# A change to a kernel

A Trainium2 kernel in Tile. Each change is traced through the code before it is run; then its result is given, and at the end why.

## The inputs

From the reference program:

~~~python
D_MODEL = 1024
BATCH = 1
SEQ = 256
DEPTH = 2
MEM_LEN = 256
LRU_WIDTH = D_MODEL // 2
LRU_BLOCKS = 8
LRU_BLOCK_DIM = LRU_WIDTH // LRU_BLOCKS
LRU_CONV = 4
LRU_C = 8.0
NSA_HEADS = 8
NSA_KV_HEADS = 2
HEAD_DIM = 64
CMP_LEN = 32
CMP_STRIDE = 16
CMP_HIDDEN = 128
SEL_BLOCK = 64
SEL_TOP = 16
WINDOW = 512
NSA_QBLOCK = 64
ROPE_THETA = 500000.0
ROT_DIM = HEAD_DIM // 4
SC_WIDTH = D_MODEL
SC_CONV = 3
XA_HEADS = 4
XA_HEAD_DIM = D_MODEL // XA_HEADS
N_GROUPS = 4
EXPERTS_PER_GROUP = 4
N_EXPERTS = N_GROUPS * EXPERTS_PER_GROUP
TOP_K = 2
D_EXPERT = D_MODEL // 2
EPS = 1e-6
NEG = -1e30
FORCE = 1e9
N_EVEN = (DEPTH + 1) // 2
N_ODD = DEPTH // 2
MIX_WIDTH = LRU_WIDTH + NSA_HEADS * HEAD_DIM
EVEN_SPLITS = (LRU_WIDTH, LRU_WIDTH, NSA_HEADS * HEAD_DIM) + (NSA_KV_HEADS * HEAD_DIM,) * 6 + (NSA_HEADS * 3,)
EVEN_PROJ = int(sum(EVEN_SPLITS))
EVEN_OFFSETS = tuple(int(o) for o in np.cumsum(EVEN_SPLITS)[:-1])
kernel_name = 'hybrid_rglru_nsa_shortconv_hmoe'
~~~

The reference program's inputs, by name, type and shape:

~~~text
x: float32 [1, 256, 1024]
mem: float32 [1, 256, 1024]
positions: int32 [1, 256]
norm_mix: float32 [2, 1024]
norm_xattn: float32 [2, 1024]
norm_mem: float32 [2, 1024]
norm_ffn: float32 [2, 1024]
norm_final: float32 [1024]
even_w_in: float32 [1, 1024, 2328]
even_w_out: float32 [1, 1024, 1024]
lru_conv_w: float32 [1, 4, 512]
lru_conv_b: float32 [1, 512]
lru_w_r: float32 [1, 8, 64, 64]
lru_b_r: float32 [1, 512]
lru_w_i: float32 [1, 8, 64, 64]
lru_b_i: float32 [1, 512]
lru_lambda: float32 [1, 512]
nsa_cmp_pos_k: float32 [1, 32, 64]
nsa_cmp_w1_k: float32 [1, 2048, 128]
nsa_cmp_w2_k: float32 [1, 128, 64]
nsa_cmp_pos_v: float32 [1, 32, 64]
nsa_cmp_w1_v: float32 [1, 2048, 128]
nsa_cmp_w2_v: float32 [1, 128, 64]
odd_w_in: float32 [1, 1024, 3072]
odd_conv_w: float32 [1, 3, 1024]
odd_w_out: float32 [1, 1024, 1024]
xa_wq: float32 [2, 1024, 1024]
xa_wk: float32 [2, 1024, 1024]
xa_wv: float32 [2, 1024, 1024]
xa_wo: float32 [2, 1024, 1024]
moe_w_group: float32 [2, 1024, 4]
moe_b_group: float32 [2, 4]
moe_w_expert: float32 [2, 1024, 16]
moe_b_expert: float32 [2, 16]
moe_w_gate: float32 [2, 16, 1024, 512]
moe_w_up: float32 [2, 16, 1024, 512]
moe_w_down: float32 [2, 16, 512, 1024]
~~~

## The kernel

This version passes the check below. Parts that the changes do not touch are left out, as marked.

~~~python
from contextlib import ExitStack, nullcontext
import numpy as np
import concourse.bass as bass
import concourse.tile as tile
from concourse import mybir
from concourse._compat import with_exitstack
F32 = mybir.dt.float32
F32R = mybir.dt.float32r
BF16 = mybir.dt.bfloat16
I32 = mybir.dt.int32
AF = mybir.ActivationFunctionType
ALU = mybir.AluOpType
AX = mybir.AxisListType
PSUM = bass.MemoryType.PSUM
D = 1024
T = 256
TT = 2
J = 8
NEG = -1e30
EPS = 1e-6
NE = 16
DE = 512
CAP = 64
NX = 7
C_GELU = 0.7978845608028654
A_GELU = 0.044715
def bits(v, n):
    m, e = np.frexp(v)
    return float(np.ldexp(np.floor(np.ldexp(m, n)), int(e) - n))
def pieces(v, n, count):
    out = []
    for _ in range(count - 1):
        p = bits(v, n)
        out.append(p)
        v -= p
    out.append(float(np.float32(v)))
    return out
TWO_PI = pieces(6.283185307179586476925286766559, 10, 5)
INV_FREQ = [float(v) for v in (500000.0 ** (-np.arange(8) / 8.0)).astype(np.float32)]
@with_exitstack
def hybrid_trunk_kernel(ctx: ExitStack, tc: tile.TileContext, x, mem, positions, norm_mix, norm_xattn,
# ... lines 42 to 47 left out
    V, S, P, G = nc.vector, nc.scalar, nc.tensor, nc.gpsimd
    const = ctx.enter_context(tc.tile_pool(name="const", bufs=1))
    act8 = ctx.enter_context(tc.tile_pool(name="act8", bufs=4))
    kvp = ctx.enter_context(tc.tile_pool(name="kvp", bufs=1))
    spl = ctx.enter_context(tc.tile_pool(name="spl", bufs=3))
    sm = ctx.enter_context(tc.tile_pool(name="sm", bufs=2))
    wpool = ctx.enter_context(tc.tile_pool(name="wpool", bufs=6))
    psum = {t: ctx.enter_context(tc.tile_pool(name="ps" + t, bufs=n, space=PSUM))
            for t, n in (("A", 3), ("B", 2), ("C", 2), ("O", 1))}
    mctx = ExitStack()
    mix = mctx.enter_context(tc.tile_pool(name="mix", bufs=1))
    def bank(tag, name="ps"):
        return psum[tag].tile([128, 512], F32, tag=tag, name=name + tag)
    def busy(w, src, n):
        ps = bank("O", "busy")
        for _ in range(n):
            P.matmul(ps[:, 0:src.free_size()], w, src, start=True, stop=True)
    def b8(name, dt=F32):
        return act8.tile([128, 2048], dt, tag="b8", name=name)
    def x8(shape, name, dt=F32):
        return extra.tile(shape, dt, tag="x", name=name)
    def first(n=4000):
        return tc.high_priority(offset=n)
    ones_b = const.tile([128, 128], BF16, name="ones_b")
    V.memset(ones_b, 1.0)
    busy(ones_b, ones_b[:, None, :].to_broadcast([128, 4, 128]), 16)
    h = const.tile([128, TT, D], F32, name="h")
    for tt in range(TT):
        nc.sync.dma_start(h[:, tt, :], x[0, tt * 128:(tt + 1) * 128, :])
    jp = mix.tile([128, 128], I32, name="jp")
    G.iota(jp, pattern=[[1, 128]], base=0, channel_multiplier=-1)
    ident = const.tile([128, 128], F32, name="ident")
    V.tensor_scalar(ident, jp, 0.0, None, op0=ALU.is_equal)
    ident_b = mix.tile([128, 128], BF16, name="ident_b")
    V.tensor_copy(ident_b, ident)
    caus_b = mix.tile([128, 128], BF16, name="caus_b")
    V.tensor_scalar(caus_b, jp, 0.0, NEG, op0=ALU.is_gt, op1=ALU.mult)
    upper_b = const.tile([128, 128], BF16, name="upper_b")
    V.tensor_scalar(upper_b, jp, 0.0, None, op0=ALU.is_gt)
    iota64 = const.tile([128, CAP], F32, name="iota64")
    G.iota(iota64, pattern=[[1, CAP]], base=1, channel_multiplier=0, allow_small_or_imprecise_dtypes=True)
    earlier = const.tile([128, 4, 4], F32, name="earlier")
    G.iota(earlier, pattern=[[1, 4], [-1, 4]], base=0, channel_multiplier=0, allow_small_or_imprecise_dtypes=True)
    V.tensor_scalar(earlier, earlier, 0.0, None, op0=ALU.is_gt)
    cm_i = mix.tile([128, TT, 15], F32, name="cm_i")
    G.iota(cm_i, pattern=[[128, TT], [-16, 15]], base=-31, channel_multiplier=1,
           allow_small_or_imprecise_dtypes=True)
    cm01 = mix.tile([128, TT, 15], F32, name="cm01")
    V.tensor_scalar(cm01, cm_i, 0.0, None, op0=ALU.is_ge)
    cmneg = mix.tile([128, TT, 15], F32, name="cmneg")
    V.tensor_scalar(cmneg, cm_i, 0.0, NEG, op0=ALU.is_lt, op1=ALU.mult)
    two_id = const.tile([128, 20], F32, name="two_id")
    V.tensor_add(two_id, ident[:, 0:20], ident[:, 64:84])
    mhalf = const.tile([128, 2], F32, name="mhalf")
    V.memset(mhalf, -0.5)
    gains = {}
    def load_gain(nm, src, l):
        t = const.tile([128, J], F32, name=f"{nm}{l}")
        nc.sync.dma_start(t, src[l].rearrange("(p j) -> p j", j=J))
        gains[nm, l] = t
    rows = mix.tile([88, 128], F32, name="rows")
# ... lines 109 to 122 left out
    def load_router(l):
        t = const.tile([128, J, 20], F32, name=f"wr{l}")
        nc.sync.dma_start(t[:, :, 0:4], moe_w_group[l].rearrange("(p j) e -> p j e", j=J))
        nc.sync.dma_start(t[:, :, 4:20], moe_w_expert[l].rearrange("(p j) e -> p j e", j=J))
        wr.append(t)
        b = const.tile([128, 20], F32, name=f"rb{l}")
        nc.sync.dma_start(b[:, 0:4], moe_b_group[l:l + 1, :].broadcast_to([128, 4]))
        nc.sync.dma_start(b[:, 4:20], moe_b_expert[l:l + 1, :].broadcast_to([128, 16]))
        rb.append(b)
        G.tensor_mul(t, t, gains["ffn", l][:, :, None].to_broadcast([128, J, 20]))
    def square_sum(src, acc, eng):
        junk = (sm if eng == "S" else mix).tile([128, 512], BF16, name="junk" + eng, tag="junk" + eng, bufs=1)
        if eng == "S":
            S.activation(junk, src, AF.Square, accum_out=acc)
        else:
            V.scalar_tensor_tensor(junk, src, 1.0, src, op0=ALU.mult, op1=ALU.mult, accum_out=acc)
    def sumsq(src, engs="SV"):
        ss = sm.tile([128, 2, TT], F32, name="ss")
        for tt in range(TT):
            for half in range(2):
                square_sum(src[:, tt, half * 512:(half + 1) * 512], ss[:, half, tt:tt + 1], engs[half])
        return ss
    ss_of_h = []
    def h_add(tt, half, ps, ss=None):
        hs = h[:, tt, half * 512:(half + 1) * 512]
        V.tensor_add(hs, hs, ps)
        if ss is not None:
            square_sum(hs, ss[:, half, tt:tt + 1], "S")
    def new_ss():
        ss = sm.tile([128, 2, TT], F32, name="ss2")
        ss_of_h.append(ss)
        return ss
    def rstd_of(ss):
        ms = sm.tile([128, TT], F32, name="ms")
        V.tensor_add(ms, ss[:, 0, :], ss[:, 1, :])
        V.tensor_scalar(ms, ms, 1.0 / D, EPS, op0=ALU.mult, op1=ALU.add)
        rs = sm.tile([128, TT], F32, name="rs")
        G.tensor_tensor(rs, ms, mhalf, op=ALU.pow)
        return rs
    def norm_T(src, ss, g, name, xs, tags="BC"):
        rs = rstd_of(ss)
        V.tensor_scalar(xs[:, 0, :], src[:, 0, :], rs[:, 0:1], None, op0=ALU.mult)
# ... lines 165 to 179 left out
    def wtile(shape, name="w"):
        return wpool.tile(shape, F32, tag="w", name=name)
    def load_cols(w2d, c0, n, jlo, jn):
        t = wtile([128, jn, n])
        nc.sync.dma_start(t, w2d.rearrange("(p j) n -> p j n", j=J)[:, jlo:jlo + jn, c0:c0 + n])
        return t
    def load_blk(w2d, c0, n, klo, kn):
        t = wtile([128, kn, n])
        nc.sync.dma_start(t, w2d.rearrange("(k p) n -> p k n", p=128)[:, klo:klo + kn, c0:c0 + n])
        return t
    def split(t):
        a, n = t.shape[1], t.shape[2]
        hi = spl.tile([128, a, n], F32R, tag="hi", name="hi")
        lo = spl.tile([128, a, n], F32R, tag="lo", name="lo")
        S.copy(hi, t)
        V.tensor_sub(lo, t, hi.bitcast(F32))
        return hi, lo
    def unit_splits(t):
        n = t.shape[2]
        per = 1024 // n
        out = []
        for s0 in range(0, t.shape[1], per):
            hi, lo = split(t[:, s0:s0 + per, :])
            out += [(hi[:, jj], lo[:, jj]) for jj in range(per)]
        return out
    def proj_T(loads, xh, xl, ps):
        for load, k0 in loads:
            parts = unit_splits(load())
            for tt in range(TT):
                sl = slice(tt * 128, (tt + 1) * 128)
                for jj, (hi, lo) in enumerate(parts):
                    k = k0 + jj
                    P.matmul(ps[tt], xh[:, k, sl], hi, start=(k == 0), stop=False)
                    P.matmul(ps[tt], xh[:, k, sl], lo, start=False, stop=False)
                    P.matmul(ps[tt], xl[:, k, sl], hi, start=False, stop=(k == J - 1))
            yield
    def proj_F(loads, xh, xl, ps):
        for load, k0 in loads:
# ... lines 218 to 237 left out
            yield
    def col_loads(w2d, c0, n=512):
        if n == 256:
            return [(lambda: load_cols(w2d, c0, n, 0, 8), 0)]
        return [(lambda j0=j0: load_cols(w2d, c0, n, j0, 4), j0) for j0 in (0, 4)]
    def blk_loads(w2d, c0):
        return [(lambda k0=k0: load_blk(w2d, c0, 512, k0, 4), k0) for k0 in (0, 4)]
    def gen_F(w2d, c0, n, xh, xl, use):
        ps = [bank("A", "F").rearrange("p (f t) -> p f t", f=2) for _ in range(n // 256)]
        for last, _ in enumerate(proj_F(col_loads(w2d, c0, n), xh, xl, ps)):
            if last == (0 if n == 256 else 1):
                for i, b in enumerate(ps):
                    use(i, b)
            yield
    def gen_T(loads, xh, xl, use):
        ps = [bank("A", "T") for _ in range(TT)]
        for last, _ in enumerate(proj_T(loads, xh, xl, ps)):
            if last == 1:
                for tt in range(TT):
                    use(tt, ps[tt])
            yield
    def run(gen, n=10 ** 6):
        for _ in range(n):
            if next(gen, 0) == 0:
                return
    kv_tiles = {}
    def gen_kv(l):
        m = kvp.tile([128, 2048], F32, tag="VM", name=f"mem{l}").rearrange("p (t d) -> p t d", t=TT)
        for tt in range(TT):
# ... lines 267 to 269 left out
        KT = kvp.tile([128, J, T], F32, tag="KT", name="KT")
        for half in range(2):
            def use(i, b):
                S.copy(KT[:, half * 4 + 2 * i:half * 4 + 2 * i + 2, :], b)
            yield from gen_F(xa_wk[l], half * 512, 512, mh, ml, use)
        VM = kvp.tile([128, TT, D], F32, tag="VM", name="VM")
        kv_tiles[l] = KT, VM
        for half in range(2):
            def use(tt, b):
                S.copy(VM[:, tt, half * 512:(half + 1) * 512], b)
            yield from gen_T(col_loads(xa_wv[l], half * 512), mh, ml, use)
    def out_proj(loads_of, xh, xl):
        ss = new_ss()
        for half in range(2):
            def use(tt, b):
                h_add(tt, half, b, ss)
            run(gen_T(loads_of(half), xh, xl, use))
    def cross_attn(l, kv, n_before, n_mid):
# ... lines 288 to 292 left out
            def use(i, b):
                S.copy(qT[:, half * 4 + 2 * i:half * 4 + 2 * i + 2, :], b)
            run(gen_F(xa_wq[l], half * 512, 512, xh, xl, use))
        run(kv, n_mid)
        KT, VM = kv_tiles[l]
        Pt = x8([128, TT, 4, T], "Pt")
        PT = x8([128, 2, 4, T], "PT")
        scale = 1.0 / 16.0
        units = [(tt, hp) for tt in range(TT) for hp in range(2)]
        sco = {}
        def score(u):
            tt, hp = units[u]
            s = sco[u] = bank("B", "s").rearrange("p (h m) -> p h m", h=2)
            for hh in range(2):
                hd = 2 * hp + hh
                for k in range(2):
                    P.matmul(s[:, hh, :], qT[:, 2 * hd + k, tt * 128:(tt + 1) * 128], KT[:, 2 * hd + k, :],
                             start=(k == 0), stop=(k == 1))
        with first():
            score(0)
            score(1)
            for u, (tt, hp) in enumerate(units):
                s = sco.pop(u)
                mx = sm.tile([128, 2], F32, name="xmx")
                V.tensor_reduce(mx, s, axis=AX.X, op=ALU.max)
                nm = sm.tile([128, 2], F32, name="xnm")
                V.tensor_scalar(nm, mx, -scale, None, op0=ALU.mult)
                su = sm.tile([128, 2], F32, name="xsu")
# ... lines 321 to 323 left out
                rc = sm.tile([128, 2], F32, name="xrc")
# ... lines 325 to 347 left out
    def route(mp, l, hT, rs, between):
        lg_ps = bank("C", "lg")[:, 0:T]
        lgT = mp.tile([128, T], F32, name="lgT", tag="s2", bufs=3)
# ... lines 351 to 360 left out
        for tt in range(TT):
            P.matmul(lp[:, tt, :], lgT[:, tt * 128:(tt + 1) * 128], two_id, start=True, stop=True)
        busy(ident, lgT, 8)
        def small(name, *shape):
            return sm.tile([128] + list(shape), F32, name=name, bufs=1)
        NG = 5 * TT
        lo = small("lo", NG, 4)
        for tt in range(TT):
# ... lines 369 to 371 left out
        scratch = mp.tile([128, 512], F32, name="scratch", tag="s2", bufs=3)
        above, ties = (scratch[:, i * 160:(i + 1) * 160].rearrange("p (g e f) -> p g e f", e=4, f=4) for i in (0, 1))
        V.tensor_tensor(ties, a, b, op=ALU.is_equal)
        V.tensor_mul(ties, ties, earlier[:, None, :, :].to_broadcast([128, NG, 4, 4]))
        V.tensor_tensor(above, a, b, op=ALU.is_gt)
        V.tensor_add(above, above, ties)
        rank = small("rank", NG, 4)
        V.tensor_reduce(rank, above, axis=AX.X, op=ALU.add)
        one, s12 = small("one", NG, 4), small("s12", NG, 4)
        V.tensor_scalar(one, rank, 0.0, None, op0=ALU.is_equal)
        V.tensor_scalar(s12, rank, 1.0, None, op0=ALU.is_le)
        def experts(x):
            return x.rearrange("p (t g) e -> p t g e", t=TT)[:, :, 1:5, :]
        def group_of(x):
            return x.rearrange("p (t g) e -> p t g e", t=TT)[:, :, 0, :]
        shape = [128, TT, 4, 4]
        gsel = group_of(one)[:, :, :, None].to_broadcast(shape)
        selb = sm.tile([128, TT, NE], BF16, name="selb", bufs=1)
# ... lines 390 to 396 left out
        posm = small("posm", TT, NE)
        V.scalar_tensor_tensor(posm, cps[:, 0:2, :], 1.0, selb, op0=ALU.add, op1=ALU.mult)
        m1, m2 = small("m1", NG), small("m2", NG)
        V.tensor_reduce(m1, lo, axis=AX.X, op=ALU.max)
# ... lines 401 to 407 left out
        V.tensor_reduce(m2, second, axis=AX.X, op=ALU.add)
        gs = small("gs", TT)
        V.tensor_reduce(gs, gx, axis=AX.X, op=ALU.add)
# ... lines 411 to 414 left out
        V.tensor_scalar(wa, m2, 1.0, None, op0=ALU.add)
# ... lines 416 to 422 left out
        G.tensor_add(two, two, first_w)
        gate = small("gate", TT, NE)
        G.tensor_tensor(gate.rearrange("p t (g e) -> p t g e", g=4), experts(two), gsel, op=ALU.mult)
        cmax = small("cmax", 1)
        V.tensor_reduce(cmax, cps[:, 2, :], axis=AX.X, op=ALU.max)
        over = sm.tile([128, 1], I32, name="over", bufs=1)
        V.tensor_scalar(over, cmax, float(-CAP), None, op0=ALU.add)
        return gate, posm, over
    def dispatch(mp, l, xs, gate, posm, e0, n):
        Pm = mp.tile([128, TT, n, CAP], F32R, name="Pm", tag="s2", bufs=3)
        PG = mp.tile([128, TT, n, CAP], F32, name="PG", tag="s2", bufs=3)
        for tt in range(TT):
            V.tensor_tensor(Pm[:, tt], iota64[:, None, :].to_broadcast([128, n, CAP]),
                            posm[:, tt, e0:e0 + n, None].to_broadcast([128, n, CAP]), op=ALU.is_equal)
            G.tensor_tensor(PG[:, tt], Pm[:, tt].bitcast(F32),
                            gate[:, tt, e0:e0 + n, None].to_broadcast([128, n, CAP]), op=ALU.mult)
        N = n * CAP
        Xg = [mp.tile([128, J, 128], F32, name="XgT", tag="XgT", bufs=2) for _ in range(n // 2)]
        per = 512 // N
        def gather(lo, hi):
            for j0 in range(lo, hi, per):
                ps = bank("B", "g").rearrange("p (j s) -> p j s", j=per)
                for jj in range(per):
                    i = 0
                    for tt in range(TT):
                        for part in xs:
                            P.matmul(ps[:, jj, :], part[:, tt, :, j0 + jj],
                                     Pm[:, tt].rearrange("p e s -> p (e s)"), start=(i == 0), stop=(i == 3))
                            i += 1
                for jj in range(per):
                    j = j0 + jj
                    for pi in range(n // 2):
                        src, g = ps[:, jj, pi * 128:(pi + 1) * 128], gains["ffn", l][:, j:j + 1]
                        if j % 2:
                            S.activation(Xg[pi][:, j, :], src, AF.Copy, scale=g)
                        else:
                            V.tensor_scalar(Xg[pi][:, j, :], src, g, None, op0=ALU.mult)
        pairs = [[X] for X in Xg]
        def rest():
            gather(J // 2, J)
            for pi in range(n // 2):
                PT = mp.tile([128, T], F32R, name="PT", bufs=2)
                gsl = mp.tile([128, 1], F32, name="gsl", bufs=3)
                pj = sm.tile([128, T], BF16, name="pj", tag="junkS", bufs=1)
                ptp = bank("C", "pt")[:, 0:T]
                for tt in range(TT):
                    P.transpose(ptp[:, tt * 128:(tt + 1) * 128],
                                PG[:, tt, 2 * pi:2 * pi + 2, :].rearrange("p e s -> p (e s)"), ident)
                V.tensor_scalar(PT, ptp, 0.0, None, op0=ALU.is_gt)
                S.activation(pj, ptp, AF.Copy, accum_out=gsl)
                pairs[pi] += [PT, gsl]
        gather(0, J // 2)
        return pairs, rest
    DOWN = [(0, D, 0, 2), (0, D, 2, 2)]
    DOWN_LAST = [(0, 512, 0, 4), (512, 512, 0, 2), (512, 512, 2, 2)]
    DOWN_ROWS = [(c0, 512, j, 1) for c0 in (0, 512) for j in range(4)]
    def pair_chunks(l, e0, step, down):
        for w3 in (moe_w_gate[l], moe_w_up[l]):
            for j0 in range(0, J, step):
                for i in range(2):
                    yield [step, DE], w3[e0 + i].rearrange("(p j) f -> p j f", j=J)[:, j0:j0 + step, :]
        w3 = [moe_w_down[l][e0 + i].rearrange("(p j) n -> p j n", j=4) for i in range(2)]
        for c0, cn, j0, jn in down:
            for i in range(2):
                yield [jn, cn], w3[i][:, j0:j0 + jn, c0:c0 + cn]
    class Stream:
        def __init__(self, chunks, ring):
            self.chunks, self.ring, self.n, self.ready = chunks, ring, 0, []
            for _ in ring:
                self.load()
        def load(self):
            c = next(self.chunks, None)
            if c is None:
                return
# ... lines 497 to 501 left out
            for i, (pool, tag) in enumerate(slot):
                t = pool.tile([128, n, cols], F32, tag=tag, name="we")
# ... lines 504 to 506 left out
        def take(self, n):
            out, self.ready = self.ready[:n], self.ready[n:]
            return out
        def used(self, n):
            for _ in range(n):
                self.load()
    class Direct:
        def __init__(self, chunks, pool):
            self.chunks, self.pool = chunks, pool
        def take(self, n):
            t = self.pool.tile([128, n, 1, 512], F32, tag="XgT", name="wov", bufs=2)
            for i in range(n):
                nc.sync.dma_start(t[:, i], next(self.chunks)[1])
            return [[t[:, i, 0, :]] for i in range(n)]
        def used(self, n):
            pass
    def expert_pair(mp, stream, pair, step, cuts, ss=None, rest=None):
        XgT = pair[0]
        acc = {}
        for nm in "gu":
            acc[nm] = bank("A", "e" + nm)
            for j0 in range(0, J, step):
                with first() if rest else nullcontext():
                    ws = stream.take(2)
                    for jj in range(step):
                        j = j0 + jj
                        for i in range(2):
                            P.matmul(acc[nm][i * 64:(i + 1) * 64, :], XgT[:, j, i * 64:(i + 1) * 64], ws[i][jj],
                                     start=(j == 0), stop=(j == J - 1))
                    stream.used(2)
                    if rest:
                        rest()
                        rest = None
        PT, gsl = pair[1:]
        hs = mp.tile([128, DE], F32, name="hs", tag="s2", bufs=3)
        S.activation(hs, acc["g"], AF.Tanh, scale=0.5)
        V.scalar_tensor_tensor(hs, hs, 1.0, acc["g"], op0=ALU.add, op1=ALU.mult)
        V.scalar_tensor_tensor(hs, hs, 0.5, acc["u"], op0=ALU.mult, op1=ALU.mult)
        hp = bank("C", "h").rearrange("p (j s) -> p j s", j=4)
        h4 = hs.rearrange("p (f j) -> p f j", j=4)
        for j in range(4):
            P.transpose(hp[:, j, :], h4[:, :, j], ident)
        hT = mp.tile([128, 4, 128], F32, name="hT", tag="s2", bufs=3)
        S.copy(hT, hp)
        py = [bank("A", "ey"), bank("O", "ey")]
        def down(nh, j, i, w):
            P.matmul(py[nh][i * 64:(i + 1) * 64, :], hT[:, j, i * 64:(i + 1) * 64], w,
                     start=(j == 0), stop=(j == 3))
        def back(nh):
            yh = mp.tile([128, 512], F32R, name="yh", tag="s2", bufs=3)
            yl = mp.tile([128, 512], F32R, name="yl", tag="s2", bufs=3)
            S.activation(yh, py[nh], AF.Copy, scale=gsl)
            V.scalar_tensor_tensor(yl, py[nh], gsl, yh.bitcast(F32), op0=ALU.mult, op1=ALU.subtract)
            for tt in range(TT):
                po = bank("B", "po")
                ts_ = slice(tt * 128, (tt + 1) * 128)
                P.matmul(po, PT[:, ts_], yh, start=True, stop=False)
                P.matmul(po, PT[:, ts_], yl, start=False, stop=True)
                h_add(tt, nh, po, ss)
        for c0, cn, j0, jn in cuts:
            ws = stream.take(2)
            halves = range(c0 // 512, (c0 + cn) // 512)
            for jj in range(jn):
                for nh in halves:
                    for i in range(2):
                        down(nh, j0 + jj, i, ws[i][jj][:, nh * 512 - c0:nh * 512 - c0 + 512])
            stream.used(2)
            if j0 + jn == 4:
                for nh in halves:
                    back(nh)
    def moe(l, ring, fill=None, n_fill=0):
        with ExitStack() as mctx:
            mp = mctx.enter_context(tc.tile_pool(name=f"moe{l}", bufs=1, reuse_waits="tile"))
            if fill is not None:
                run(fill, n_fill)
            stream = Stream((c for e in range(0, NE, 2) for c in pair_chunks(l, e, 4, DOWN_LAST if e == NE - 2 else DOWN)), ring)
            with first():
                rs = rstd_of(ss_of_h[-1])
                hT = [mp.tile([128, J // 2, T], F32, name="hTr", tag="XgT", bufs=2) for _ in range(2)]
                s4 = h.rearrange("p t (a j) -> p t a j", j=J)
                for jp2 in range(J // 2):
                    ps = bank("BC"[jp2 % 2], "n").rearrange("p (j t) -> p j t", j=2)
                    for jj in range(2):
                        for tt in range(TT):
                            P.transpose(ps[:, jj, tt * 128:(tt + 1) * 128], s4[:, tt, :, 2 * jp2 + jj], ident)
                    (S.copy if jp2 % 2 else V.tensor_copy)(hT[jp2 // 2][:, jp2 % 2 * 2:jp2 % 2 * 2 + 2, :], ps)
                xsh = b8("xsh", F32R).rearrange("p (t d) -> p t d", t=TT)
                xsl = b8("xsl", F32R).rearrange("p (t d) -> p t d", t=TT)
                V.tensor_scalar(xsh[:, 0, :], h[:, 0, :], rs[:, 0:1], None, op0=ALU.mult)
                S.activation(xsh[:, 1, :], h[:, 1, :], AF.Copy, scale=rs[:, 1:2])
                def low_part():
                    V.scalar_tensor_tensor(xsl[:, 0, :], h[:, 0, :], rs[:, 0:1], xsh[:, 0, :].bitcast(F32),
                                           op0=ALU.mult, op1=ALU.subtract)
                    for c in (slice(0, 512), slice(512, D)):
                        t = mp.tile([128, 512], F32, name="xt", tag="s2", bufs=3)
                        S.activation(t, h[:, 1, c], AF.Copy, scale=rs[:, 1:2])
                        G.tensor_sub(xsl[:, 1, c], t, xsh[:, 1, c].bitcast(F32))
                xs = [t.rearrange("p t (a j) -> p t a j", j=J) for t in (xsh, xsl)]
                gate, posm, over = route(mp, l, hT, rs, low_part)
                posm2 = sm.tile([128, TT, NE], F32, name="posm2", bufs=1)
                G.tensor_copy(posm2, posm)
            for q in range(4):
                if q == 3:
                    n_over = nc.values_load(over[0:1, 0:1])
                    with tc.If(n_over > 0):
                        with tc.For_i(0, 3, 1):
                            V.tensor_scalar(posm2, posm2, float(-CAP), None, op0=ALU.add)
                            rest = Direct((c for e in range(0, NE, 2) for c in pair_chunks(l, e, 1, DOWN_ROWS)), mp)
                            for e in range(0, NE, 2):
                                pairs, last_part = dispatch(mp, l, xs, gate, posm2, e, 2)
                                last_part()
                                expert_pair(mp, rest, pairs[0], 1, DOWN_ROWS)
                with first(4000 if q == 0 else 1000):
                    pairs, last_part = dispatch(mp, l, xs, gate, posm, 4 * q, 4)
                    if q:
                        last_part()
                for pi, pair in enumerate(pairs):
                    last = q == 3 and pi == 1
                    expert_pair(mp, stream, pair, 4, DOWN_LAST if last else DOWN, new_ss() if last else None,
                                last_part if q == pi == 0 else None)
    def even_mixer(kv_fill):
        w = even_w_in[0]
        load_gain("mix", norm_mix, 0)
        xh, xl = norm_T(h, sumsq(h), gains["mix", 0], "x", kvp.tile([128, TT, D], F32, tag="KT", name="xs"))
        Xp = mix.tile([128, 2, 2, 128], F32, name="Xp")
        def use_kc(i, ps):
            for kv in range(2):
                for g in range(2):
                    for par in range(2):
                        (V.tensor_copy if par else S.copy)(Xp[par * 64:(par + 1) * 64, kv, g, :],
                                                           ps[g * 64:(g + 1) * 64, kv, par::2])
        run(gen_F(w, 1536, 256, xh, xl, use_kc))
        wgl = mix.tile([128, J, 24], F32, name="wgl")
        nc.sync.dma_start(wgl, w.rearrange("(p j) n -> p j n", j=J)[:, :, 2304:2328])
        load_rows()
        pos_i = mix.tile([128, TT], I32, name="pos_i")
        nc.sync.dma_start(pos_i, positions[0].rearrange("(t p) -> p t", p=128))
        w2 = {}
        for nm, src in (("k", nsa_cmp_w2_k), ("v", nsa_cmp_w2_v)):
            t = mix.tile([128, 64], F32, name=f"w2{nm}")
            nc.sync.dma_start(t, src[0])
            w2[nm] = t
        kv_tm = mix.tile([128, TT, 512], F32, name="kv_tm")
        run(gen_T(col_loads(w, 1792), xh, xl, lambda tt, b: S.copy(kv_tm[:, tt, :], b)))
        glh = mix.tile([128, J, 24], F32R, name="glh")
        gll = mix.tile([128, J, 24], F32R, name="gll")
# ... lines 653 to 659 left out
        glT = mix.tile([24, T], F32, name="glT")
# ... lines 661 to 671 left out
        pf = mix.tile([128, TT], F32, name="pf", bufs=1)
        V.tensor_copy(pf, pos_i)
        def t16(name):
            return mix.tile([128, TT, 8], F32, name=name, bufs=1)
# ... lines 676 to 680 left out
        def rint(o, i, sc):
            V.tensor_scalar(o, i, sc, magic, op0=ALU.mult, op1=ALU.add)
            V.tensor_scalar(o, o, -magic, None, op0=ALU.add)
# ... lines 684 to 686 left out
        def red(kk, f):
            V.scalar_tensor_tensor(r, kk, -f, r, op0=ALU.mult, op1=ALU.add)
# ... lines 689 to 703 left out
        V.tensor_tensor(kt, kt, r, op=ALU.max)
        V.tensor_scalar(kt, kt, -1.0, 1.5707963267948966, op0=ALU.mult, op1=ALU.add)
        S.activation(cs, kt, AF.Sin)
        q_tm = mix.tile([128, TT, 512], F32, name="q_tm", tag="qtm")
        def use_q(tt, b):
            S.copy(q_tm[:, tt, :].rearrange("p (hh g d) -> p g hh d", g=2, hh=4),
                   b.rearrange("p (g hh d) -> p g hh d", g=2, hh=4))
        run(gen_T(col_loads(w, 1024), xh, xl, use_q))
        kcT = mix.tile([128, 15], F32, name="kcT")
        vc = mix.tile([15, 2, 64], F32, name="vc")
        for kv in range(2):
            Xq = mix.tile([128, 16, 2, 15], F32, name="Xq", tag="Pu", bufs=2)
# ... lines 716 to 725 left out
            hcT = mix.tile([128, 30], F32, name="hcT")
            t1 = mix.tile([128, 30], F32, name="ht1")
# ... lines 728 to 745 left out
        qr = mix.tile([128, TT, 512], F32, name="qr", tag="qr")
        G.tensor_copy(qr.rearrange("p t (h d) -> p (t h) d", d=64)[:, :, 16:],
                      q_tm.rearrange("p t (h d) -> p (t h) d", d=64)[:, :, 16:])
        rt = [mix.tile([128, 8, 8], F32, name=f"rt{i}", bufs=1) for i in range(4)]
        def rope(srcs, dsts, tt, n):
            a, b = srcs
            shp = [128, n, 8]
            c_b = cs[:, tt, None, :].to_broadcast(shp)
            s_b = sn[:, tt, None, :].to_broadcast(shp)
            tl = [t[:, 0:n, :] for t in rt]
            V.tensor_mul(tl[0], a, c_b)
            V.tensor_mul(tl[1], b, s_b)
            V.tensor_mul(tl[2], b, c_b)
            V.tensor_mul(tl[3], a, s_b)
            V.tensor_sub(dsts[0], tl[0], tl[1])
            V.tensor_add(dsts[1], tl[2], tl[3])
        qnT = mix.tile([128, 4, T], F32, name="qnT")
        qrT = mix.tile([128, 4, T], F32, name="qrT")
        kT = mix.tile([128, 2, T], F32, name="kT")
        for tt in range(TT):
# ... lines 766 to 781 left out
        gates = mix.tile([128, TT, 8, 3], F32, name="gates")
        gp = bank("C", "tp")[:, 0:48]
        for tt in range(TT):
            P.transpose(gp[:, tt * 24:(tt + 1) * 24], glT[:, tt * 128:(tt + 1) * 128], ident[0:24, 0:24])
        gates2 = gates.rearrange("p t h b -> p (t h b)")
        S.activation(gates2, gp, AF.Tanh, scale=0.5)
        V.tensor_scalar(gates2, gates2, 0.5, 0.5, op0=ALU.mult, op1=ALU.add)
        xlr = mix.tile([128, 4, T + 3], F32, name="xlr", tag="xlr")
# ... lines 790 to 792 left out
        on = mix.tile([128, 4, T], F32, name="on")
        for tt in range(TT):
            ts_ = slice(tt * 128, (tt + 1) * 128)
            O4 = bank("O", "O").rearrange("p (h t) -> p h t", h=4)
            Pc = mix.tile([128, 2, 4, 15], F32, name="Pc")
# ... lines 798 to 804 left out
            mx = mix.tile([128, 8], F32, name="cmx", bufs=2)
# ... lines 806 to 808 left out
            su = mix.tile([128, 8], F32, name="csu", bufs=2)
# ... lines 810 to 814 left out
            for g in range(2):
# ... lines 816 to 818 left out
                PcT = mix.tile([15, 4, 128], F32, name="PcT", tag="PTu", bufs=2)
# ... lines 820 to 822 left out
            N = 128 * (tt + 1)
            units = [(br, h0) for br in range(2) for h0 in range(0, 4, nh)]
            for ui, (br, h0) in enumerate(units):
                Pu = mix.tile([128, 2, nh, N], F32, name="Pu", tag="Pu", bufs=2)
# ... lines 827 to 835 left out
                mx = mix.tile([128, 2, nh], F32, name="smx", tag="smx", bufs=2)
                for g in range(2):
                    V.tensor_reduce(mx[:, g, :], ss[g], axis=AX.X, op=ALU.max)
                nm = mix.tile([128, 2, nh], F32, name="snm", tag="snm", bufs=2)
                V.tensor_scalar(nm, mx, -sc, None, op0=ALU.mult)
                su = mix.tile([128, 2, nh], F32, name="ssu", tag="ssu", bufs=2)
# ... lines 842 to 848 left out
                for g in range(2):
# ... lines 850 to 854 left out
                    PT = mix.tile([128, tt + 1, nh, 128], F32, name="PTu", tag="PTu", bufs=2)
# ... lines 856 to 862 left out
        def t4(name):
            return mix.tile([128, 4], F32, name=name, bufs=1)
        ax, y, z, z2, pl, sp2 = (t4(n) for n in ("spa", "spy", "spz", "spz2", "spp", "sp2"))
        V.tensor_scalar(ax, lam, -1.0, None, op0=ALU.mult)
        V.tensor_tensor(y, ax, lam, op=ALU.min)
        ee = t4("spe")
        V.memset(ee, 2.718281828459045)
        G.tensor_tensor(y, ee, y, op=ALU.pow)
        V.tensor_scalar(z, y, 2.0, None, op0=ALU.add)
# ... lines 872 to 879 left out
        V.tensor_scalar(ax, ax, 0.0, None, op0=ALU.max)
        V.scalar_tensor_tensor(sp2, z, 2.0, ax, op0=ALU.mult, op1=ALU.add)
        V.tensor_scalar(sp2, sp2, 2.0, None, op0=ALU.mult)
        hb = mix.tile([128, 8], F32, name="hb", bufs=1)
        V.tensor_scalar(hb, RT[:, 20:28], 0.5, None, op0=ALU.mult)
        bd = {}
        for nm, src in (("r", lru_w_r), ("i", lru_w_i)):
            t = mix.tile([128, 4, 128], F32, name=f"bd{nm}")
# ... lines 888 to 892 left out
        gel = mix.tile([128, 4, T], F32, name="gel")
        run(gen_F(w, 512, 512, xh, xl, lambda i, b: S.copy(gel[:, 2 * i:2 * i + 2, :], b)))
        xc = mix.tile([128, 4, T], F32, name="xc", tag="qr")
        tr = mix.tile([128, 4, T], F32, name="tr")
        ti = mix.tile([128, 4, T], F32, name="ti")
        rc = mix.tile([128, 4, T], F32, name="rc", tag="qtm")
        tg = mix.tile([128, 4, T], F32, name="tg", tag="xlr")
# ... lines 900 to 904 left out
        for b in range(4):
            ps = bank("A", "lg").rearrange("p (f t) -> p f t", f=2)
            for i, nm in enumerate("ri"):
                P.matmul(ps[:, i, :], bd[nm][:, b, :], xc[:, b, :], start=True, stop=True)
            for i, dst in enumerate((tr, ti)):
                S.activation(dst[:, b, :], ps[:, i, :], AF.Tanh, bias=hb[:, 4 * i + b:4 * i + b + 1], scale=0.5)
            S.activation(tr[:, b, :], tr[:, b, :], AF.Tanh, bias=sp2[:, b:b + 1], scale=sp2[:, b:b + 1])
            G.tensor_scalar(rc[:, b, :], tr[:, b, :], 1.0, None, op0=ALU.add)
            V.reciprocal(rc[:, b, :], rc[:, b, :])
            G.tensor_mul(tr[:, b, :], tr[:, b, :], rc[:, b, :])
            G.tensor_mul(rc[:, b, :], rc[:, b, :], tr[:, b, :])
            V.scalar_tensor_tensor(ti[:, b, :], ti[:, b, :], 1.0, xc[:, b, :], op0=ALU.add, op1=ALU.mult)
            G.tensor_scalar(tr[:, b, :], tr[:, b, :], -2.0, 1.0, op0=ALU.mult, op1=ALU.add)
        S.activation(tg, gel, AF.Square)
        G.tensor_scalar(tg, tg, A_GELU, 1.0, op0=ALU.mult, op1=ALU.add)
        G.tensor_mul(tg, tg, gel)
        S.activation(tg, tg, AF.Tanh, scale=C_GELU)
        G.tensor_scalar(tg, tg, 1.0, None, op0=ALU.add)
        G.tensor_mul(tg, tg, gel)
        run(kv_fill, 2)
        S.activation(rc, rc, AF.Sqrt)
        yh = b8("yh", F32R).rearrange("p (f t) -> p f t", f=J)
        yl = b8("yl", F32R).rearrange("p (f t) -> p f t", f=J)
        for b in range(4):
            V.tensor_mul(ti[:, b, :], ti[:, b, :], rc[:, b, :])
            V.tensor_tensor_scan(xc[:, b, :], tr[:, b, :], ti[:, b, :], 0.0, op0=ALU.mult, op1=ALU.add)
            V.scalar_tensor_tensor(xc[:, b, :], xc[:, b, :], 0.5, tg[:, b, :], op0=ALU.mult, op1=ALU.mult)
            S.copy(yh[:, b, :], xc[:, b, :])
# ... lines 933 to 936 left out
        def loads(half):
            c0 = half * 512
            def attn_rows():
                b = wtile([128, 4, 512])
                for g in range(2):
                    nc.sync.dma_start(b[g * 64:(g + 1) * 64], even_w_out[0, 512 + g * 256:768 + g * 256, c0:c0 + 512]
                                      .rearrange("(k d) n -> d k n", d=64))
                return b
            return [(lambda: load_blk(even_w_out[0], c0, 512, 0, 4), 0), (attn_rows, 4)]
# ... lines 946 to 969 left out
            def use_b(i, ps):
                y2 = yc[:, 2 * i:2 * i + 2, :]
                fs = slice(4 * half + 2 * i, 4 * half + 2 * i + 2)
                V.tensor_mul(y2, y2, ps)
                S.copy(yh[:, fs, :], y2)
                V.tensor_sub(yl[:, fs, :], y2, yh[:, fs, :].bitcast(F32))
            run(gen_F(w, c0, 512, xh, xl, use_b))
        out_proj(lambda half: blk_loads(odd_w_out[0], half * 512), yh, yl)
    RT = const.tile([128, 88], F32, name="RT")
# ... lines 979 to 981 left out
    extra = ctx.enter_context(tc.tile_pool(name="extra", bufs=NX, reuse_waits="tile"))
    load_gain("xat", norm_xattn, 0)
    load_gain("ffn", norm_ffn, 0)
    load_router(0)
    cross_attn(0, kv0, 2, 2)
    x, b = [[(extra, "x")]], [[(act8, "b8")]]
    ring = (x * (NX - 3) + b + [[(kvp, "KT")]] + x * 2 + [[(kvp, "VM")]] + x + b + [[(wpool, "w")]] * 6
            + [[(spl, "hi"), (spl, "lo")]] * 3)
    moe(0, ring)
    load_gain("mem", norm_mem, 1)
    kv1 = gen_kv(1)
    load_gain("mix", norm_mix, 1)
    load_gain("xat", norm_xattn, 1)
    load_gain("ffn", norm_ffn, 1)
    load_router(1)
    odd_mixer(kv1, 1)
    cross_attn(1, kv1, 4, 4)
    moe(1, ring)
    with first():
        gf = extra.tile([128, D], F32, name="gf", tag="x")
        nc.sync.dma_start(gf, norm_final.rearrange("(a d) -> a d", a=1).broadcast_to([128, D]))
    hg = [spl.tile([128, D], F32, name="hg", tag=t) for t in ("hi", "lo")]
    quarters = [(half, tt, slice(half * 512, (half + 1) * 512)) for half in range(2) for tt in range(TT)]
    for n, (half, tt, sl) in enumerate(quarters):
        (V if n == 3 else G).tensor_mul(hg[tt][:, sl], h[:, tt, sl], gf[:, sl])
    rs = rstd_of(ss_of_h[-1])
    for half, tt, sl in quarters:
# ... lines 1009 to 1013 left out
_INS = ['x', 'mem', 'positions', 'norm_mix', 'norm_xattn', 'norm_mem', 'norm_ffn', 'norm_final', 'even_w_in',
# ... lines 1015 to 1018 left out
_OUTS = [((1, 256, 1024), 'float32')]
def kernel(**inputs):
# ... lines 1021 to 1024 left out
    for name in _INS:
        a = np.ascontiguousarray(inputs[name])
        arrays[f"in_{name}_dram"] = a
        args.append(nc.dram_tensor(f"in_{name}_dram", a.shape, mybir.dt.from_np(a.dtype), kind="ExternalInput").ap())
    for i, (shape, dtype) in enumerate(_OUTS):
        dt = mybir.dt.from_np(np.dtype(dtype))
        args.append(nc.dram_tensor(f"out_{i}_dram", shape, dt, kind="ExternalOutput").ap())
# ... lines 1032 to 1036 left out
~~~

## The check

Each version is built for the chip and then run in the instruction-level simulator with its race detector on. The run must end, and the outputs must be finite and agree with the reference within bounds. A version can fail by a data race, a semaphore race, a deadlock, NaN or inf, wrong values, a read of memory that it has not written, or a refusal by the build. The simulator fills memory that was never written with NaN and refuses most reads of bytes that still belong to an earlier tile. Tile gives a tile its slot at its first write; tiles of one tag take their slots in the order in which the code first writes them, while other ready work may be reordered; a deadlock over slots is found when the kernel is built.

## Change 1, to the kernel above

~~~diff
--- before.py
+++ after.py
@@ -7,6 +7,7 @@
 F32 = mybir.dt.float32
 F32R = mybir.dt.float32r
 BF16 = mybir.dt.bfloat16
+F16 = mybir.dt.float16
 I32 = mybir.dt.int32
 AF = mybir.ActivationFunctionType
 ALU = mybir.AluOpType
@@ -22,6 +23,7 @@
 DE = 512
 CAP = 64
 NX = 7
+SCALE = 1024.0
 C_GELU = 0.7978845608028654
 A_GELU = 0.044715
 def bits(v, n):
@@ -129,7 +131,9 @@
         nc.sync.dma_start(b[:, 0:4], moe_b_group[l:l + 1, :].broadcast_to([128, 4]))
         nc.sync.dma_start(b[:, 4:20], moe_b_expert[l:l + 1, :].broadcast_to([128, 16]))
         rb.append(b)
-        G.tensor_mul(t, t, gains["ffn", l][:, :, None].to_broadcast([128, J, 20]))
+        g = gains["ffn", l]
+        G.tensor_mul(t, t, g[:, :, None].to_broadcast([128, J, 20]))
+        G.tensor_scalar(g, g, 1.0 / SCALE, None, op0=ALU.mult)
     def square_sum(src, acc, eng):
         junk = (sm if eng == "S" else mix).tile([128, 512], BF16, name="junk" + eng, tag="junk" + eng, bufs=1)
         if eng == "S":
@@ -429,12 +433,12 @@
         V.tensor_scalar(over, cmax, float(-CAP), None, op0=ALU.add)
         return gate, posm, over
     def dispatch(mp, l, xs, gate, posm, e0, n):
-        Pm = mp.tile([128, TT, n, CAP], F32R, name="Pm", tag="s2", bufs=3)
+        Pm = mp.tile([128, TT, n, CAP], F16, name="Pm", tag="s2", bufs=3)
         PG = mp.tile([128, TT, n, CAP], F32, name="PG", tag="s2", bufs=3)
         for tt in range(TT):
             V.tensor_tensor(Pm[:, tt], iota64[:, None, :].to_broadcast([128, n, CAP]),
                             posm[:, tt, e0:e0 + n, None].to_broadcast([128, n, CAP]), op=ALU.is_equal)
-            G.tensor_tensor(PG[:, tt], Pm[:, tt].bitcast(F32),
+            G.tensor_tensor(PG[:, tt], Pm[:, tt],
                             gate[:, tt, e0:e0 + n, None].to_broadcast([128, n, CAP]), op=ALU.mult)
         N = n * CAP
         Xg = [mp.tile([128, J, 128], F32, name="XgT", tag="XgT", bufs=2) for _ in range(n // 2)]
@@ -477,14 +481,23 @@
     DOWN_LAST = [(0, 512, 0, 4), (512, 512, 0, 2), (512, 512, 2, 2)]
     DOWN_ROWS = [(c0, 512, j, 1) for c0 in (0, 512) for j in range(4)]
     def pair_chunks(l, e0, step, down):
+        parts = []
         for w3 in (moe_w_gate[l], moe_w_up[l]):
-            for j0 in range(0, J, step):
-                for i in range(2):
-                    yield [step, DE], w3[e0 + i].rearrange("(p j) f -> p j f", j=J)[:, j0:j0 + step, :]
+            parts.append([([step, DE], w3[e0 + i].rearrange("(p j) f -> p j f", j=J)[:, j0:j0 + step, :])
+                          for j0 in range(0, J, step) for i in range(2)])
         w3 = [moe_w_down[l][e0 + i].rearrange("(p j) n -> p j n", j=4) for i in range(2)]
-        for c0, cn, j0, jn in down:
-            for i in range(2):
-                yield [jn, cn], w3[i][:, j0:j0 + jn, c0:c0 + cn]
+        parts.append([([jn, cn], w3[i][:, j0:j0 + jn, c0:c0 + cn]) for c0, cn, j0, jn in down for i in range(2)])
+        return parts
+    def chunks_in_turn(l):
+        for e in range(0, NE, 2):
+            yield from sum(pair_chunks(l, e, 1, DOWN_ROWS), [])
+    def chunks_ahead(l):
+        down = []
+        for e in range(0, NE, 2):
+            gate, up, next_down = pair_chunks(l, e, 4, DOWN_LAST if e == NE - 2 else DOWN)
+            yield from gate + down + up
+            down = next_down
+        yield from down
     class Stream:
         def __init__(self, chunks, ring):
             self.chunks, self.ring, self.n, self.ready = chunks, ring, 0, []
@@ -537,17 +550,21 @@
                     if rest:
                         rest()
                         rest = None
+                if nm == "g" and j0 + step in (J // 2, J):
+                    yield
         PT, gsl = pair[1:]
         hs = mp.tile([128, DE], F32, name="hs", tag="s2", bufs=3)
         S.activation(hs, acc["g"], AF.Tanh, scale=0.5)
         V.scalar_tensor_tensor(hs, hs, 1.0, acc["g"], op0=ALU.add, op1=ALU.mult)
         V.scalar_tensor_tensor(hs, hs, 0.5, acc["u"], op0=ALU.mult, op1=ALU.mult)
+        yield
         hp = bank("C", "h").rearrange("p (j s) -> p j s", j=4)
         h4 = hs.rearrange("p (f j) -> p f j", j=4)
         for j in range(4):
             P.transpose(hp[:, j, :], h4[:, :, j], ident)
         hT = mp.tile([128, 4, 128], F32, name="hT", tag="s2", bufs=3)
         S.copy(hT, hp)
+        yield
         py = [bank("A", "ey"), bank("O", "ey")]
         def down(nh, j, i, w):
             P.matmul(py[nh][i * 64:(i + 1) * 64, :], hT[:, j, i * 64:(i + 1) * 64], w,
@@ -579,7 +596,7 @@
             mp = mctx.enter_context(tc.tile_pool(name=f"moe{l}", bufs=1, reuse_waits="tile"))
             if fill is not None:
                 run(fill, n_fill)
-            stream = Stream((c for e in range(0, NE, 2) for c in pair_chunks(l, e, 4, DOWN_LAST if e == NE - 2 else DOWN)), ring)
+            stream = Stream(chunks_ahead(l), ring)
             with first():
                 rs = rstd_of(ss_of_h[-1])
                 hT = [mp.tile([128, J // 2, T], F32, name="hTr", tag="XgT", bufs=2) for _ in range(2)]
@@ -590,40 +607,57 @@
                         for tt in range(TT):
                             P.transpose(ps[:, jj, tt * 128:(tt + 1) * 128], s4[:, tt, :, 2 * jp2 + jj], ident)
                     (S.copy if jp2 % 2 else V.tensor_copy)(hT[jp2 // 2][:, jp2 % 2 * 2:jp2 % 2 * 2 + 2, :], ps)
-                xsh = b8("xsh", F32R).rearrange("p (t d) -> p t d", t=TT)
-                xsl = b8("xsl", F32R).rearrange("p (t d) -> p t d", t=TT)
-                V.tensor_scalar(xsh[:, 0, :], h[:, 0, :], rs[:, 0:1], None, op0=ALU.mult)
-                S.activation(xsh[:, 1, :], h[:, 1, :], AF.Copy, scale=rs[:, 1:2])
+                xsb = act8.tile([128, 2, TT, D], F16, tag="b8", name="xs")
+                xsh, xsl = xsb[:, 0], xsb[:, 1]
+                rsx = sm.tile([128, TT], F32, name="rsx")
+                V.tensor_scalar(rsx, rs, SCALE, None, op0=ALU.mult)
+                V.tensor_scalar(xsh[:, 0, :], h[:, 0, :], rsx[:, 0:1], None, op0=ALU.mult)
+                S.activation(xsh[:, 1, :], h[:, 1, :], AF.Copy, scale=rsx[:, 1:2])
                 def low_part():
-                    V.scalar_tensor_tensor(xsl[:, 0, :], h[:, 0, :], rs[:, 0:1], xsh[:, 0, :].bitcast(F32),
+                    V.scalar_tensor_tensor(xsl[:, 0, :], h[:, 0, :], rsx[:, 0:1], xsh[:, 0, :],
                                            op0=ALU.mult, op1=ALU.subtract)
                     for c in (slice(0, 512), slice(512, D)):
                         t = mp.tile([128, 512], F32, name="xt", tag="s2", bufs=3)
-                        S.activation(t, h[:, 1, c], AF.Copy, scale=rs[:, 1:2])
-                        G.tensor_sub(xsl[:, 1, c], t, xsh[:, 1, c].bitcast(F32))
-                xs = [t.rearrange("p t (a j) -> p t a j", j=J) for t in (xsh, xsl)]
+                        S.activation(t, h[:, 1, c], AF.Copy, scale=rsx[:, 1:2])
+                        G.tensor_sub(xsl[:, 1, c], t, xsh[:, 1, c])
+                xs = [xsb[:, i].rearrange("p t (a j) -> p t a j", j=J) for i in range(2)]
                 gate, posm, over = route(mp, l, hT, rs, low_part)
                 posm2 = sm.tile([128, TT, NE], F32, name="posm2", bufs=1)
                 G.tensor_copy(posm2, posm)
-            for q in range(4):
-                if q == 3:
-                    n_over = nc.values_load(over[0:1, 0:1])
-                    with tc.If(n_over > 0):
-                        with tc.For_i(0, 3, 1):
-                            V.tensor_scalar(posm2, posm2, float(-CAP), None, op0=ALU.add)
-                            rest = Direct((c for e in range(0, NE, 2) for c in pair_chunks(l, e, 1, DOWN_ROWS)), mp)
-                            for e in range(0, NE, 2):
-                                pairs, last_part = dispatch(mp, l, xs, gate, posm2, e, 2)
-                                last_part()
-                                expert_pair(mp, rest, pairs[0], 1, DOWN_ROWS)
-                with first(4000 if q == 0 else 1000):
-                    pairs, last_part = dispatch(mp, l, xs, gate, posm, 4 * q, 4)
-                    if q:
-                        last_part()
-                for pi, pair in enumerate(pairs):
-                    last = q == 3 and pi == 1
-                    expert_pair(mp, stream, pair, 4, DOWN_LAST if last else DOWN, new_ss() if last else None,
-                                last_part if q == pi == 0 else None)
+            def overflow():
+                n_over = nc.values_load(over[0:1, 0:1])
+                with tc.If(n_over > 0):
+                    with tc.For_i(0, 3, 1):
+                        V.tensor_scalar(posm2, posm2, float(-CAP), None, op0=ALU.add)
+                        rest = Direct(chunks_in_turn(l), mp)
+                        for e in range(0, NE, 2):
+                            pairs, last_part = dispatch(mp, l, xs, gate, posm2, e, 2)
+                            last_part()
+                            run(expert_pair(mp, rest, pairs[0], 1, DOWN_ROWS))
+            def experts():
+                for q in range(4):
+                    with first() if q == 0 else nullcontext():
+                        pairs, last_part = dispatch(mp, l, xs, gate, posm, 4 * q, 4)
+                        if q:
+                            last_part()
+                    for pi, pair in enumerate(pairs):
+                        last = q == 3 and pi == 1
+                        yield expert_pair(mp, stream, pair, 4, DOWN_LAST if last else DOWN, new_ss() if last else None,
+                                          last_part if q == pi == 0 else None)
+            pairs = experts()
+            cur = next(pairs)
+            run(cur, 3)
+            for n in range(1, NE // 2):
+                if n == 6:
+                    overflow()
+                nxt = next(pairs)
+                run(nxt, 1)
+                run(cur, 1)
+                run(nxt, 1)
+                run(cur)
+                run(nxt, 1)
+                cur = nxt
+            run(cur)
     def even_mixer(kv_fill):
         w = even_w_in[0]
         load_gain("mix", norm_mix, 0)
@@ -880,6 +914,8 @@
         V.tensor_scalar(ax, ax, 0.0, None, op0=ALU.max)
         V.scalar_tensor_tensor(sp2, z, 2.0, ax, op0=ALU.mult, op1=ALU.add)
         V.tensor_scalar(sp2, sp2, 2.0, None, op0=ALU.mult)
+        sp4 = t4("sp4")
+        V.tensor_scalar(sp4, sp2, -2.0, None, op0=ALU.mult)
         hb = mix.tile([128, 8], F32, name="hb", bufs=1)
         V.tensor_scalar(hb, RT[:, 20:28], 0.5, None, op0=ALU.mult)
         bd = {}
@@ -908,13 +944,11 @@
                 P.matmul(ps[:, i, :], bd[nm][:, b, :], xc[:, b, :], start=True, stop=True)
             for i, dst in enumerate((tr, ti)):
                 S.activation(dst[:, b, :], ps[:, i, :], AF.Tanh, bias=hb[:, 4 * i + b:4 * i + b + 1], scale=0.5)
-            S.activation(tr[:, b, :], tr[:, b, :], AF.Tanh, bias=sp2[:, b:b + 1], scale=sp2[:, b:b + 1])
-            G.tensor_scalar(rc[:, b, :], tr[:, b, :], 1.0, None, op0=ALU.add)
-            V.reciprocal(rc[:, b, :], rc[:, b, :])
-            G.tensor_mul(tr[:, b, :], tr[:, b, :], rc[:, b, :])
-            G.tensor_mul(rc[:, b, :], rc[:, b, :], tr[:, b, :])
+            S.activation(rc[:, b, :], tr[:, b, :], AF.Tanh, bias=sp2[:, b:b + 1], scale=sp2[:, b:b + 1])
+            S.activation(tr[:, b, :], tr[:, b, :], AF.Exp, bias=sp4[:, b:b + 1], scale=sp4[:, b:b + 1])
             V.scalar_tensor_tensor(ti[:, b, :], ti[:, b, :], 1.0, xc[:, b, :], op0=ALU.add, op1=ALU.mult)
-            G.tensor_scalar(tr[:, b, :], tr[:, b, :], -2.0, 1.0, op0=ALU.mult, op1=ALU.add)
+            for _ in range(2):
+                V.scalar_tensor_tensor(rc[:, b, :], tr[:, b, :], 1.0, rc[:, b, :], op0=ALU.add, op1=ALU.mult)
         S.activation(tg, gel, AF.Square)
         G.tensor_scalar(tg, tg, A_GELU, 1.0, op0=ALU.mult, op1=ALU.add)
         G.tensor_mul(tg, tg, gel)
@@ -922,7 +956,7 @@
         G.tensor_scalar(tg, tg, 1.0, None, op0=ALU.add)
         G.tensor_mul(tg, tg, gel)
         run(kv_fill, 2)
-        S.activation(rc, rc, AF.Sqrt)
+        S.activation(rc, rc, AF.Sqrt, scale=0.25)
         yh = b8("yh", F32R).rearrange("p (f t) -> p f t", f=J)
         yl = b8("yl", F32R).rearrange("p (f t) -> p f t", f=J)
         for b in range(4):
@@ -985,7 +1019,7 @@
     load_router(0)
     cross_attn(0, kv0, 2, 2)
     x, b = [[(extra, "x")]], [[(act8, "b8")]]
-    ring = (x * (NX - 3) + b + [[(kvp, "KT")]] + x * 2 + [[(kvp, "VM")]] + x + b + [[(wpool, "w")]] * 6
+    ring = (x * (NX - 3) + b + [[(kvp, "KT")]] + x * 2 + [[(kvp, "VM")]] + x + b * 2 + [[(wpool, "w")]] * 6
             + [[(spl, "hi"), (spl, "lo")]] * 3)
     moe(0, ring)
     load_gain("mem", norm_mem, 1)
~~~

### Trace

1. The hunks in order.
- `F16` and `SCALE = 1024.0` are added.
- `load_router`: `gains["ffn", l]` is divided by SCALE in place on GpSimd after the router multiply.
- `dispatch`: `Pm` becomes F16 (tag s2, bufs 3), and the bitcast is dropped.
- `pair_chunks` returns lists; `chunks_ahead` orders gate(n), down(n-1), up(n).
- `expert_pair` becomes a generator with four yields (banks A, B, C, O; tag s2).
- `moe`: `xsb` is one F16 b8 tile, `rsx` is new; `overflow()`, `experts()` and an interleaving loop replace the q loop.
- `even_mixer`: `sp4` is new, the LRU arithmetic is rewritten, and Sqrt gets `scale=0.25`.
- `ring` gets a third b8 entry.

2. Does the scaling cancel? `xsh + xsl` holds 1024·h·rs and the gather output is multiplied by g/1024. The router weights are multiplied before `g` is scaled, and both instructions name `g`, so Tile orders them. `route` receives the unscaled `rs`. A normalised row of 1024 elements has |x| ≤ 32, so |1024·x| ≤ 32768, which is below the fp16 limit of 65504. The gather matmul has F16 on both sides and fp32 in PSUM.

3. Is the LRU rewrite equal? With u = sp2·(tr+1) and t = tanh u, the old code gives a = 1 − 2t/(1+t) = e^(−2u) and rc = t/(1+t)². The new code gives tr = exp(−2u) = a and rc = t(1+a)² = 4t/(1+t)², since 1+a = 2/(1+t). `scale=0.25` restores the old value. `rc` reads `tr` before the Exp overwrites it.

4. Do the b8 slots fit? `xsb` is 2·2·1024·2 = 8192 bytes, the size of one [128, 2048] fp32 slot. One `xsb` and three ring entries fill `bufs=4`. The body of `load` is partly left out.

5. Does the chunk order match the takes? Gate, up and DOWN each have 4 chunks, and DOWN_LAST has 6. The yields fall after gate j0=0, after gate j0=4, after `hs`, and after `hT`. In trip n the calls take gate(n) first half, nothing (transposes of n−1), gate(n) second half, down(n−1), then up(n). That is `gate + down + up`. Pair 0 takes gate then up with `down = []`. The final `run(cur)` takes down(7), which has 6 chunks and three cuts.

6. Do the A banks (3 slots) suffice? In trip 1, g0 and u0 are released once `hs` of pair 0 is computed. Then g1 is written, ey0 is written and released after `back(0)`, u1 follows, and g2 can take the slot freed by ey0. At most g, ey and u are live together, which fits.

7. Do the s2 slots suffice when `dispatch` is interleaved? In trip 1 the order is hs0, hT0, yh, yl, yh, yl, hs1. Tile hs0 is released after its transposes, so hT0, yh and yl make three. In trip 2, `next(pairs)` runs `dispatch` while hs1 is live, which gives hs1, Pm and PG. Pm is released after the gathers and PG after the transposes. The gathers need XgT slots, which are freed by the up matmuls of pairs 0 and 1, already traced. hT1 then takes the slot of Pm or PG. This closes.

8. Do `PT` and `gsl` fit? The lines are `PT = mp.tile([128, T], F32R, name="PT", bufs=2)` and `gsl ... bufs=3`. In trip 2, PT0 is released because `back` of pair 0 was traced in trip 1. PT1 stays live until `back` of pair 1, which is traced later in trip 2 by `run(cur)`. `dispatch` for q=1 writes PT2 into the slot of PT0. PT3 has no slot until `back(1)` of pair 1 has read PT1. For `gsl`, the tiles gsl1, gsl2 and gsl3 fit in 3 slots.

9. Does the stall of PT3 form a cycle outside the If? The read of PT1 in `back` needs hp1 (bank C), hT1, down(1) and `po`. Bank C has 2 slots and tiles are first written in code order: ptp2, ptp3, hp1. Tile ptp2 is released once PT2 and gsl2 are written. ptp3 holds one slot until PT3 is written, and hp1 takes the other.
For s2, the transposes for pi=1 need only a C slot, so PG is released. hs1 is released after its transposes, and hT1, yh and yl fit.
Tile pj for pi=1 can run because gsl3 has a slot, so junkS is freed.
The write of PT3 may be placed after `back` of pair 1, since other ready work may be reordered, and the next PT tile comes only at q=2. There is no cycle in trips 2 and 4.

10. What is live when `overflow()` is traced at n == 6? `cur` is pair 5, which has been run up to its third yield. hs5 is written and its readers, the transposes, are traced after the If. PT5 and gsl5 are read in `back`, also after the If. PT4 is released in trip 5. g5, u5 and both XgT tiles have had their last readers traced. In the passing version the If stood between whole pairs, with no s2 or PT tile live across it.

11. Does the If body fit in what remains? The If is scheduled as one unit and the readers of hs5 are traced after it, so hs5 is likely held until the block ends. The body therefore has 2 of the 3 s2 slots. In `dispatch`, Pm and PG take both and are released after the gathers and transposes. `hs` takes one slot, `hT` takes the other, and `hs` is released after its transposes. With DOWN_ROWS the cuts (0, 512, j, 1) for j = 0..3 end in `back(0)`, and the cuts at c0 = 512 follow and read `hT` again in `down`.

12. Follow `back(0)` inside the If. The s2 slots hold hs5 and `hT`, and `yh` takes the third. `yl` needs a fourth.
- `yh` is read by `V.scalar_tensor_tensor(yl, py[nh], gsl, yh.bitcast(F32), ...)`, the very instruction that first writes `yl`, so `yh` cannot be freed before `yl` has a slot.
- `hT` could be freed if all the c0 = 512 matmuls ran first. These are traced later but depend only on `hT`, bank O and `wov` tiles of tag XgT, so they may be reordered ahead.
Step 11 alone therefore does not prove a cycle.

13. Can those matmuls run ahead? The XgT slots inside the body are both free after the up matmuls, so the `wov` tiles rotate. py[1] uses bank O, last held by ey of pair 4, which is released. The four cuts complete and `hT` is released, so `yl` gets that slot. The second `yh` and `yl` then wait for the `po` matmuls of `back(0)`, and these need only B banks. Under reordering this closes.

14. Do the other tags fit in the If? PT has one free slot beside PT5, and each body trip uses one PT that is released by its own `back` before the next is needed. `gsl` has two free slots. No C or B tile is live across the block. One more dependency remains: the order of first writes between Pm, PG and the next `hs` needs at most two slots, which are available.

15. Weighing. The arithmetic, the chunk order and the PSUM counts close on printed lines. The riskiest new accesses are two first writes that must wait for later-traced work. PT3 waits on `back` of pair 1, and it is closed by the second C slot being free for hp1. `yl` inside the If waits on the c0 = 512 `down` matmuls, and it is closed by `py[1]` sitting in `bank("O", "ey")` independently of `back(0)`. Both rest on ready work being reordered, and `reuse_waits="tile"` is not described, so a slot deadlock at build is the main alternative. The forecast is a pass, with moderate confidence.

Verdict before the run: it passes the check (chance of passing: 50 in 100).

### Result

The version deadlocked.

~~~text
DeadlockException: Deadlock detected!
Tile Pm_3615 (needed by I-3601, BassTileConditionalBlock from kernel.py::629) is waiting for a slot of tag 's2' of pool 'moe0' (bufs=3); only 1 of that tag's slots is held (by hs_3590), but this control-flow block can't start until as many are free as its body uses.
Tile we_5428 (needed by I-5429, InstDMACopy from kernel.py::517) is waiting for a slot of tag 'KT' of pool 'kvp' (bufs=1); all of that tag's slots are held by we_3396.
Tile we_5430 (needed by I-5431, InstDMACopy from kernel.py::517) is waiting for a slot of tag 'x' of pool 'extra' (bufs=7); all of that tag's slots are held by we_3408, we_3410, we_3422, we_3539, we_3574, we_3576, we_3586.
Tile we_5449 (needed by I-5450, InstDMACopy from kernel.py::517) is waiting for a slot of tag 'VM' of pool 'kvp' (bufs=1); all of that tag's slots are held by we_3420.
Tile we_5463 (needed by I-5464, InstDMACopy from kernel.py::517) is waiting for a slot of tag 'b8' of pool 'act8' (bufs=4); all of that tag's slots are held by we_3457, we_3459, we_3588, xs_2639.
Tile we_5475 (needed by I-5476, InstDMACopy from kernel.py::517) is waiting for a slot of tag 'w' of pool 'wpool' (bufs=6); all of that tag's slots are held by we_3469, we_3471, we_3486, we_3488, we_3505, we_3507.
If the tiles on a line above must be live at the same time, raise bufs= for their tag or give some of them another tag.
  line 1066, in kernel: with tile.TileContext(nc) as tc:
~~~

## Trying a fix

The message says that the conditional block needs slots of s2 (bufs=3) that are not free: hs_3590 holds one. The body alone uses three at once, `hT`, `yh` and `yl`. The held tile is pair 5's `hs`. At n == 6, `cur` stands at its third yield, so the transposes that release `hs` are traced after `overflow()`. They write `hp` in bank C, whose first write must follow the body's C tiles, so block and transposes wait for each other. The interleaving loop set it off. PT5 and gsl5 cross the block too. A repair must finish pair 5 before the If. Running `cur` there takes down(5) before gate(6), so `chunks_ahead` must yield in that order at e == 12. Placing the call after the loop's own `run(cur)` would leave pair 6 live instead.

~~~diff
--- before.py
+++ after.py
@@ -496,5 +496,5 @@
         for e in range(0, NE, 2):
             gate, up, next_down = pair_chunks(l, e, 4, DOWN_LAST if e == NE - 2 else DOWN)
-            yield from gate + down + up
+            yield from (down + gate + up if e == 12 else gate + down + up)
             down = next_down
         yield from down
@@ -650,4 +650,5 @@
             for n in range(1, NE // 2):
                 if n == 6:
+                    run(cur)
                     overflow()
                 nxt = next(pairs)
~~~

The If again stands between whole pairs, as in the passing version, with no s2, PT, gsl, XgT or PSUM tile of an expert pair live across it. In trip 6 the later `run(cur)` calls find an exhausted generator and do nothing, and the takes are down(5), gate(6), up(6), matching the stream. The other trips keep their interleaving. The remaining risk is a fault that the build failure hid, such as fp16 accuracy or the rewritten LRU arithmetic. Chance of passing: 82 in 100.

The patched version passed the check.

The run confirms that finishing pair 5 before the `If`, with the chunks of that trip reordered to match, gets past the build and the check; the patched version was not run on a chip. It does not show which tags besides s2 would have blocked, nor either hunk alone. The wait of pair 5's transposes on bank C is inferred from the order of first writes, since the message names no tile of that bank. Finishing pair 5 first is one repair and not, as said above, the only possible one: the message itself also suggests another tag, and giving the body's tiles tags of their own was not tried. The patch cures the fault for the check. It gives up the overlap of pair 5 with pair 6 and with the last `dispatch`, and keeps the rest of the change.

## Why change 1 failed

The rule comes from the message: the block "can't start until as many are free as its body uses". That many slots must be free before the body runs. The message does not print how many the body uses; three is the peak counted in the printed code. Before the change the `If` stood between whole expert pairs, so no s2 tile was live across it and all three slots were free for the body.

On a chip. The build stops while the instructions are being ordered, so no program exists and nothing reaches a chip.

On a chip. The build stops while the instructions are being ordered, so no program exists and nothing reaches a chip.

The trace in hindsight. Steps 10 and 11 had the cause in hand: hs5 is live across the `If` and the body has "2 of the 3 s2 slots". Step 13 dismissed it: "The four cuts complete and `hT` is released, so `yl` gets that slot." It assumed that the block could start with two of the three s2 slots free and that later-traced work is moved ahead to free one. In code order the `DOWN_ROWS` cuts at c0 = 512 read `hT` after `back(0)`, so `hT`, `yh` and `yl` need three slots beside hs5, four against `bufs=3`. That count should have decided the forecast. Step 12 rightly found that "`yl` needs a fourth" and then set it aside on the same assumption, and step 15 rests on it too. Step 14's "at most two slots" is right for `Pm`, `PG` and the next `hs`, but leaves out `hT`, `yh` and `yl`.

Step 14's PT count, PT5 and the one PT live in the body, is a count in code order; the message has no PT line, which does not show that PT fits. The runs do not decide it further, since the patched version has no PT tile live across the block. Step 9's wait of PT3 is not reported either. The recounts of steps 2 to 5 hold.

To carry over. When a change, such as software pipelining, puts a `tc.If` in the middle of other work, list by tag the tiles written before the block and read after it, and check that these plus the body's peak in code order at least fit `bufs`, which alone does not show that the block can start. The block does not start until its slots are free, so reordering inside the body is no ground for closing the check.
